# A change to a kernel

A Trainium2 kernel in raw Bass for eight cores. Each change is traced through the code before it is run; then its result is given, and at the end why.

## The inputs

From the reference program:

~~~python
D_MODEL = 1024
BATCH = 2
SEQ = 16384
DEPTH = 2
DEC_BATCH = 8
DEC_SEQ = 16
PAST_LEN = 1024
CHUNK = 64
WINDOW = 128
N_WIN_CHUNKS = WINDOW // CHUNK
HEAD_DIM = 64
N_Q_HEADS = 8
N_KV_HEADS = 2
GROUP = N_Q_HEADS // N_KV_HEADS
ATTN_WIDTH = N_Q_HEADS * HEAD_DIM
KV_WIDTH = N_KV_HEADS * HEAD_DIM
POOL_WINDOWS = (2, 4, 8, 16)
N_POOL_GROUPS = 4
POOL_WIDTH = 512
POOL_GROUP_DIM = POOL_WIDTH // N_POOL_GROUPS
POOL_MAXW = max(POOL_WINDOWS)
POOL_HIST = POOL_MAXW - 1
N_BRANCHES = 2
IN_WIDTH = ATTN_WIDTH + 2 * KV_WIDTH + POOL_WIDTH + N_BRANCHES * D_MODEL
D_FF = 2816
CONV_WIDTH = 3
CONV_HIST = CONV_WIDTH - 1
EPS = 1e-6
NEG_INF = -1e30
kernel_name = "hybrid_streaming_swa_pool_convffn_step"
def setup_inputs(seed: int = 0) -> dict:
    key = jax.random.key(seed)
    ks = jax.random.split(key, 24)
    def nrm(k, shape, scale):
        return jax.random.normal(k, shape, jnp.float32) * scale
    return {
        'x_prompt': nrm(ks[0], (BATCH, SEQ, D_MODEL), 1.0),
        'x_sample': nrm(ks[1], (DEC_BATCH, DEC_SEQ, D_MODEL), 1.0),
        'cache_k': nrm(ks[2], (DEPTH, DEC_BATCH, WINDOW, N_KV_HEADS, HEAD_DIM), 1.0),
        'cache_v': nrm(ks[3], (DEPTH, DEC_BATCH, WINDOW, N_KV_HEADS, HEAD_DIM), 1.0),
        'state_pool': nrm(ks[4], (DEPTH, DEC_BATCH, POOL_HIST, POOL_WIDTH), 1.0),
        'state_conv': nrm(ks[5], (DEPTH, DEC_BATCH, CONV_HIST, 2 * D_FF), 1.0),
        'norm_mix': 1.0 + nrm(ks[6], (DEPTH, D_MODEL), 0.05),
        'w_in': nrm(ks[7], (DEPTH, D_MODEL, IN_WIDTH), D_MODEL ** -0.5),
        'q_norm': 1.0 + nrm(ks[8], (DEPTH, HEAD_DIM), 0.05),
        'k_norm': 1.0 + nrm(ks[9], (DEPTH, HEAD_DIM), 0.05),
        'sinks': nrm(ks[10], (DEPTH, N_Q_HEADS), 1.0),
        'w_pool': nrm(ks[11], (DEPTH, N_POOL_GROUPS, POOL_GROUP_DIM, POOL_GROUP_DIM), POOL_GROUP_DIM ** -0.5),
        'pool_scale': 1.0 + nrm(ks[12], (DEPTH, POOL_WIDTH), 0.05),
        'w_br_attn': nrm(ks[13], (DEPTH, ATTN_WIDTH, D_MODEL), ATTN_WIDTH ** -0.5),
        'w_br_pool': nrm(ks[14], (DEPTH, POOL_WIDTH, D_MODEL), POOL_WIDTH ** -0.5),
        'gate_bias': nrm(ks[15], (DEPTH, N_BRANCHES, D_MODEL), 0.01),
        'w_out': nrm(ks[16], (DEPTH, D_MODEL, D_MODEL), D_MODEL ** -0.5),
        'norm_ffn': 1.0 + nrm(ks[17], (DEPTH, D_MODEL), 0.05),
        'w_up': nrm(ks[18], (DEPTH, D_MODEL, 2 * D_FF), D_MODEL ** -0.5),
        'conv_w': nrm(ks[19], (DEPTH, CONV_WIDTH, 2 * D_FF), CONV_WIDTH ** -0.5),
        'conv_b': nrm(ks[20], (DEPTH, 2 * D_FF), 0.01),
        'w_down': nrm(ks[21], (DEPTH, D_FF, D_MODEL), D_FF ** -0.5),
    }
~~~

## The kernel

This version passes the check below. Parts that the changes do not touch are left out, as marked.

~~~python
from contextlib import ExitStack
import numpy as np
import concourse.bass as bass
import concourse.mybir as mybir
from concourse.bass_utils import run_bass_kernel_spmd
F32 = mybir.dt.float32
BF16 = mybir.dt.bfloat16
ACTF = mybir.ActivationFunctionType
ALU = mybir.AluOpType
NCORES = 8
D = 1024
KT = 8
OWN = 4096
HALO = 384
TS = 16
TP = HALO + OWN
TT = TP + TS
EPS = 1e-6
DFF = 2816
NCH = 44
NJ = 22
PVL = 222
NXS = 4
NFG = 9
FW = 480
N0 = HALO + TS
NE = 194 + TS
MIX_UNITS = [("kv", 2048), ("q", 4096), ("pin", 4096), ("eg0", 4096), ("eg1", 4096), ("eg2", 4096), ("eg3", 4096),
             ("bra", 4096), ("brp", 4096), ("out0", 4096), ("out1", 4096)]
FFN_UNITS = [(f"up{f}", 4096) for f in range(11)] + [(f"dn{u}", 4096 if u < 5 else 2048) for u in range(6)]
UNITS = MIX_UNITS + FFN_UNITS
SIZE = dict(UNITS)
NU = len(UNITS)
UIDX = {n: i for i, (n, _) in enumerate(UNITS)}
OFF_G = [0, 8]
OFF_GB = 16
OFF_PS = 32
OFF_CW = [36, 80, 124]
OFF_CB = 168
OFF_GQ = 212
OFF_GK = 213
OFF_SK = 214
class Banks:
    def __init__(self, n=8):
        self.n = n
        self.clock = 0
        self.rel = {b: b - n for b in range(n)}
        self.busy = set()
        self.old = {}
    def get(self):
        b = min((b for b in range(self.n) if b not in self.busy), key=lambda x: self.rel[x])
        self.busy.add(b)
        return b
    def pair(self):
        c = [b for b in range(0, self.n, 2) if b not in self.busy and b + 1 not in self.busy]
        if not c:
            c = [b for b in range(self.n - 1) if b not in self.busy and b + 1 not in self.busy]
        b = min(c, key=lambda x: max(self.rel[x], self.rel[x + 1]))
        self.busy |= {b, b + 1}
        return b
    def put(self, *bs):
        for b in bs:
            self.clock += 1
            self.busy.discard(b)
            self.rel[b] = self.clock
# ... lines 66 to 71 left out
def mixer_groups(l):
# ... lines 73 to 82 left out
    g.f0 = None if l == 0 else 2
    gs.append(g)
    t = HALO if l == 0 else HALO + 128
    for i in range(1, 9):
# ... lines 87 to 93 left out
        t += g.N
        gs.append(g)
    assert t == TP
    return gs
def ffn_groups(l):
# ... lines 99 to 103 left out
    for i in range(NFG):
# ... lines 105 to 114 left out
        if g.samp:
            g.nsegs.append((g.n + 4, g.n + 4 + TS, TP))
            g.osegs.append((g.n + 2, g.n + 2 + TS, TP))
        g.zero = (g.n + 2, g.n + 4) if g.samp else None
        t += g.n
        gs.append(g)
    assert t == TP
    return gs
class Slots:
    def __init__(self):
        self.n = 0
        self.ends = {}
    def take(self, ended_by, slot=None):
        if slot is None:
            slot = self.n % NXS
            self.n += 1
        prev = self.ends.get(slot)
        self.ends[slot] = (f"xs{slot}", ended_by) if ended_by[0] == "st" else ("dve_xn", ended_by)
        return slot, prev
def order_of_work(mg, fg, nm):
    sl = Slots()
    out = []
    add = out.append
    ncast = [0]
    def cast():
        if ncast[0] < len(CASTS):
            add(("cast", ncast[0]))
            ncast[0] += 1
    def load(J, p, slot=None):
        J.slot[p], prev = sl.take((J.k, 2 * p + 1), slot)
        add(("load", J, p, prev))
    def rload(g, p, slot=None):
        g.slot[p], prev = sl.take(("st", g.k, p), slot)
        add(("rload", g, p, prev))
    def loads(J):
        for p in range(4):
            load(J, p)
    def scales(J):
        add(("root", J))
        for p in range(4):
            add(("scale", J, p))
    def projections(G, pooled=True):
        vs = [("v", G, t) for t in list(range(len(G.tiles))) + (["s"] if G.samp else [])]
        def p(j):
            return [("pin", G, j), ("win", G, j)] if pooled else []
        def d(j):
            return [("dT", G, j)] if pooled else []
        def q(c):
            return [("qk", G, c), ("sq", G, c)]
        return [q("k") + ([] if pooled else vs), p(3) + q(0) + [("rms", G, "k")], p(2) + q(1) + [("rms", G, 0)], p(1) + q(2) + [("rms", G, 1)] + d(3),
                q(3) + [("rms", G, 2)] + p(0), (vs[:2] if pooled else []) + [("rms", G, 3)] + (vs[2:] if pooled else []), d(2) + d(1) + d(0)
                + ([("pins", G)] if G.samp else []) + [("state", G)]]
    def att(G):
        n = len(G.att)
        steps = [[] for _ in range(2 * n + 1)]
        for a in range(n):
            steps[2 * a].append(("S", G, a))
            steps[2 * a + 1].append(("PV", G, a))
            steps[2 * a + 2].insert(0, ("T", G, a))
        return steps
    def att_close(*Gs):
        A = [(G, a) for G in Gs for a in range(len(G.att))]
        steps = []
        for i in range(len(A) + 2):
            steps.append(([("T",) + A[i - 2]] if 0 <= i - 2 < len(A) else []) + ([("PV",) + A[i - 1]] if 0 <= i - 1 < len(A) else [])
                         + ([("S",) + A[i]] if i < len(A) else []))
        return steps
    def mixer(l, i, steps):
        G, last = mg[l][i], i == 8
        job = nm[l, "f", 0] if last else nm[l, "m", i + 2] if 1 <= i <= 6 else None
        steps = list(steps)
        if last:
            for n in ("up0", "up1", "up2"):
                add(("wload", l, n))
        if job is not None:
            loads(job)
        for m in range(KT):
            add(("E", G, m))
            if steps:
                out.extend(steps.pop(0))
            if m in (1, 3, 5) and 1 <= i <= 7:
                cast()
            if job is not None:
                if 1 <= m <= 4:
                    add(("stat", job, m - 1))
                if m == 5:
                    add(("fold2", job))
                if m == 6:
                    add(("fold3", job))
            if last and m in (1, 3, 5):
                add(("wload", l, f"up{(m + 5) // 2}"))
                add(("wload", l, f"up{(m + 11) // 2}"))
        if last:
            add(("wload", l, "up9"))
            add(("wload", l, "up10"))
        if job is not None:
            scales(job)
        for p in range(4):
            rload(G, p)
        add(("F", G, 0, 0))
        while steps:
            out.extend(steps.pop(0))
        add(("F", G, 0, 1))
        for c in range(4):
            add(("Fx", G, c))
        add(("F", G, 1, 0))
        for c in range(4, 8):
            add(("Fx", G, c))
    def ffn_up(l, g, mid):
        for j in range(NJ):
            add(("up", g, j, 0))
            add(("up", g, j, 1))
            if j > 0:
                add(("gelu", g, j - 1))
            mid(j)
        add(("gelu", g, NJ - 1))
        if g.last or g.samp:
            add(("cstate", g))
    def ffn_down(l, g, job):
        add(("dn", g, 0, 0, 16))
        if job is not None:
            scales(job)
        for c in range(1, 4):
            add(("dn", g, c, 0, 16))
        for c in range(4):
            add(("dn", g, c, 16, NJ))
        for p in range(4):
            rload(g, p)
        for c in range(4):
            add(("dnx", g, c))
        for c in range(4, 8):
            add(("dn", g, c, 0, NJ))
        for c in range(4, 8):
            add(("dnx", g, c))
    def head():
        G0, G1, G2 = mg[0][0:3]
        n0, n1, n2 = (nm[0, "m", i] for i in range(3))
        for p in range(4):
            add(("x2k", n0, p))
        scales(n0)
        add(("xe", G0))
        for p in range(4):
            add(("x2k", n1, p))
        out.extend([("qk", G0, "k"), ("root", n1), ("sq", G0, "k"), ("scale", n1, 0)])
        out.extend([("v", G0, t) for t in (0, 1, 2, "s")])
        out.extend([("scale", n1, 1), ("scale", n1, 2), ("scale", n1, 3), ("rms", G0, "k")])
        for p in range(4):
            load(n2, p)
        for c in range(4):
            out.extend([("qk", G0, c), ("sq", G0, c)] + ([("rms", G0, c - 1)] if c else []))
        out.extend([("qk", G1, "k"), ("sq", G1, "k"), ("rms", G0, 3), ("v", G1, 0), ("v", G1, 1), ("rms", G1, "k"), ("v", G1, 2), ("v", G1, 3)])
        steps = att_close(G0)
        add(("wpt", 0))
        for c in range(4):
            out.extend([("qk", G1, c), ("sq", G1, c)] + ([("rms", G1, c - 1)] if c else []))
            out.extend(steps.pop(0))
            add(("stat", n2, c))
        for j in (3, 2, 1, 0):
            out.extend([("pin", G0, j), ("win", G0, j)])
            if j == 3:
                add(("rms", G1, 3))
        out.extend(steps.pop(0))
        add(("fold2", n2))
        steps = att_close(G1)
        for j in (3, 2, 1):
            out.extend([("pin", G1, j), ("win", G1, j)])
            out.extend(steps.pop(0))
            add(("dT", G0, j))
        add(("fold3", n2))
        scales(n2)
        add(("dT", G0, 0))
        out.extend([("qk", G2, "k"), ("sq", G2, "k"), ("dT", G1, 3)])
        out.extend([("v", G2, 0), ("v", G2, 1), ("rms", G2, "k"), ("v", G2, 2), ("v", G2, 3)])
        for c in range(4):
            out.extend([("qk", G2, c), ("sq", G2, c)] + ([("rms", G2, c - 1)] if c else []))
            if steps:
                out.extend(steps.pop(0))
            if c == 0:
                out.extend([("pin", G1, 0), ("win", G1, 0)])
            if c:
                add(("dT", G1, 3 - c))
        out.extend([("pins", G0), ("state", G0)])
        for j in (3, 2, 1):
            out.extend([("pin", G2, j), ("win", G2, j)])
            if j == 3:
                add(("rms", G2, 3))
        for f in range(4):
            add(("fold", 0, f))
        out.extend([("dT", G2, 3), ("pin", G2, 0), ("win", G2, 0)] + [("dT", G2, j) for j in (2, 1, 0)])
        return steps
    def change():
        g = fg[0][8]
        G0, G1, G2 = mg[1][0:3]
        n0, n1, n2 = (nm[1, "m", i] for i in range(3))
        def mid(j):
            if j == 0:
                loads(n1)
            if 1 <= j <= 4:
                add(("stat", n1, j - 1))
            if j == 6:
                add(("fold2", n1))
            if j == 7:
                add(("fold3", n1))
            if j == 8:
                scales(n1)
            if j == 10:
                loads(n0)
            if j in (11, 13, 15, 17):
                add(("stat", n0, (j - 11) // 2))
            if j == 18:
                add(("fold2", n0))
            if j == 19:
                add(("fold3", n0))
            if j in (3, 5, 7):
                add(("wload", 1, {3: "kv", 5: "q", 7: "pin"}[j]))
            if j == 13:
                add(("exp", 1))
        ffn_up(0, g, mid)
        add(("tables", 1))
        scales(n0)
        load(n2, 0, 4)
        load(n2, 1, 5)
        for p in projections(G1, False):
            out.extend(p)
        for c in range(4):
            add(("dn", g, c, 0, NJ))
        rload(g, 0, 0)
        rload(g, 1, 1)
        load(n2, 2, 2)
        load(n2, 3, 3)
        for c in range(4):
            add(("dnx", g, c))
        add(("xe", G0))
        for p in projections(G0):
            out.extend(p)
        for p in range(4):
            if p < 3:
                add(("pin", G1, 3 - p))
            add(("stat", n2, p))
        add(("wpt", 1))
        steps = att_close(G0, G1)
        for c in range(4, 8):
            add(("dn", g, c, 0, 11))
            out.extend(steps.pop(0))
            if c == 4:
                add(("fold2", n2))
            if c == 5:
                rload(g, 2, 0)
                rload(g, 3, 1)
            if c == 6:
                add(("fold3", n2))
                out.extend([("win", G1, 3), ("win", G1, 2), ("win", G1, 1)])
            add(("dn", g, c, 11, NJ))
        for c in range(4, 8):
            add(("dnx", g, c))
        scales(n2)
        for n in ("eg0", "brp", "bra", "eg1", "out0", "eg2", "eg3", "out1"):
            add(("wload", 1, n))
        add(("dT", G1, 3))
        *parts, rest = projections(G2)
        for p in parts:
            if p[0][0:2] == ("pin", G2):
                if p[0][2] == 3:
                    out.extend([("dT", G1, 2), ("pin", G1, 0), ("win", G1, 0)])
                if p[0][2] == 2:
                    add(("dT", G1, 1))
                if p[0][2] == 1:
                    add(("dT", G1, 0))
            out.extend(p)
            if steps:
                out.extend(steps.pop(0))
        while steps:
            out.extend(steps.pop(0))
        for f in range(4):
            add(("fold", 1, f))
        out.extend(rest)
    for l in range(2):
        begun = head() if l == 0 else []
        for i in range(9):
            steps = begun if i == 0 else att(mg[l][i + 1]) if i < 8 else []
            mixer(l, i, steps)
            if 1 <= i <= 6:
                for p in projections(mg[l][i + 2]):
                    out.extend(p)
        add(("corr", l))
        for g in fg[l]:
# ... lines 401 to 404 left out
            def mid(j):
# ... lines 406 to 409 left out
                if job is not None:
                    if j == 9:
                        loads(job)
                    if j in (11, 13, 15, 17):
                        add(("stat", job, (j - 11) // 2))
                    if j == 18:
                        add(("fold2", job))
                    if j == 20:
                        add(("fold3", job))
            ffn_up(l, g, mid)
            ffn_down(l, g, job)
    return out
CASTS = [(0, n) for n, _ in FFN_UNITS] + [(1, n) for n, _ in UNITS]
BASE = 16512
END = 229344
def build(marks, final):
    nc = bass.Bass("TRN2", target_bir_lowering=False)
    def din(name, shape, dt=F32):
        return nc.dram_tensor(name, list(shape), dt, kind="ExternalInput").ap()
    def dout(name, shape, dt=F32):
        return nc.dram_tensor(name, list(shape), dt, kind="ExternalOutput").ap()
    xT = din("xT", [KT, 128, TT])
    x0p = din("x0p", [4, 128, 2, N0])
    wun = din("wun", [2 * NU, 128, 4096])
    wpt_d = din("wpt", [2, 128, 512])
    pvec = din("pvec", [128, 2 * PVL])
    expA_d = din("expA", [128, 8, 128])
# ... lines 437 to 455 left out
    xm = [nc.dram_tensor(f"xm{l}", [KT, 128, TT], F32, kind="Internal").ap() for l in range(2)]
    x1 = nc.dram_tensor("x1", [KT, 128, TT], F32, kind="Internal").ap()
    wb = nc.dram_tensor("wb", [2 * NU, 128, 4096], BF16, kind="Internal").ap()
    with ExitStack() as es:
        off = {}
        def tile(name, shape, dt, at_):
            n = (int(np.prod(shape[1:])) * (4 if dt == F32 else 2) + 31) // 32 * 32
            off[name] = (at_, at_ + n)
            assert at_ + n <= END, name
            return nc.alloc_sbuf_tensor_at(name, list(shape), dt, offset=at_)
        top = [BASE]
        def sb(name, shape, dt):
            t = tile(name, shape, dt, top[0])
            top[0] = off[name][1]
            return t
# ... lines 471 to 491 left out
        def mixw(n):
            wt[n] = sb("w_" + n, [128, SIZE[n]], BF16)
        mixw("kv")
        mixw("q")
        mixw("pin")
        xn1 = sb("xn1", [128, KT, 512], BF16)
        dT1 = sb("dT1", [128, 4, 512], BF16)
        aT1 = sb("aT1", [128, 4, 512], BF16)
        expAB = [sb(f"exp{i}", [128, 8, 128], F32) for i in range(2)]
        PT = [sb(f"PT{i}", [128, 2, 1024], BF16) for i in range(2)]
        pinb = [sb(f"pinb{i}", [128, 528], F32) for i in range(3)]
        win = [sb(f"win{i}", [128, 528], F32) for i in range(2)]
        atok = [sb(f"atok{i}", [128, 512], BF16) for i in range(2)]
        kT = [sb(f"kT{i}", [128, 512], BF16) for i in range(2)]
        Vw = [sb(f"Vw{i}", [128, 4, 2, 66], BF16) for i in range(2)]
        wpt = sb("wpt_s", [128, 512], BF16)
        kcache = sb("kcache", [128, 128], BF16)
        Vcache = sb("Vcache", [128, 2, 66], BF16)
# ... lines 510 to 538 left out
        M = off["mixT"][0]
        onesf = tile("onesf", [128, 128], F32, off["aT0"][0])
        srt = [tile(f"srt{i}", [128, 512], F32, off[f"tg0{i}"][0]) for i in range(2)]
        sq = [tile(f"sq{i}", [128, 512], BF16, off[f"tg1{i}"][0]) for i in range(2)]
        wraw = tile("wraw", [128, 512], F32, off["atok0"][0])
        xst = [tile("xst0", [128, KT, N0], F32, M + 8192 - KT * N0 * 4), tile("xst1", [128, KT, 512], F32, off["w_out0"][0])]
# ... lines 545 to 559 left out
        psb = es.enter_context(nc.psum_tensor("psb", [128, 8, 512], F32))
        def pvc(l, o, n=1):
            return pv[:, l * PVL + o: l * PVL + o + n]
        def wv(n, k):
            return wt[n][:, 0:SIZE[n]].rearrange("p (k c) -> p k c", k=k)
        mg = [mixer_groups(l) for l in range(2)]
        fg = [ffn_groups(l) for l in range(2)]
        xn, aT, dT = [xn0, xn1], [aT0, aT1], [dT0, dT1]
        for l in range(2):
            for g in mg[l]:
# ... lines 570 to 573 left out
                g.off = g.qo = 0
                g.eA, g.eD, g.eM, g.q = aT[b], dT[b], mixT, qT
                if g.i == 0:
                    g.off = g.qo = g.C0
                    g.eX, g.eD, g.eM, g.q = xE, dE, mixE, qE
                    g.kx, g.vx = kg0, Vg0
                else:
                    g.kx, g.vx = kT[b], Vw[b]
                    if g.i == 1:
                        g.q = q1[l]
                g.att = []
                for t, c in enumerate(g.tiles):
                    q0 = max(g.C0 - c, 0)
                    if q0 >= 128 or (g.i == 0 and t == 0):
# ... lines 588 to 590 left out
                    else:
                        p = mg[l][g.i - 1]
                        kp, vp = p.kx[:, p.PE - 128:p.PE], p.vx[:, len(p.tiles) - 1]
                    g.att.append((c + q0, 128 - q0, q0, 128, kp, vp, g.kx[:, c:c + 128], g.vx[:, t]))
                if g.samp:
                    g.att.append((g.samp, TS, 0, TS, kcache[:, :], Vcache[:, :, :], kg0[:, g.samp:g.samp + TS], Vsam[:, :, :]))
            for g in fg[l]:
                g.slot = {}
        nm = {}
        for l in range(2):
            for g in mg[l]:
                J = nm[l, "m", g.i] = Norm()
# ... lines 603 to 605 left out
            for g in fg[l]:
                J = nm[l, "f", g.i] = Norm()
# ... lines 608 to 615 left out
        AG = order_of_work(mg, fg, nm)
        dram = {"xT": xT, "x1": x1, "xm0": xm[0], "xm1": xm[1]}
        def stored_by(src, t, n):
            if src == "xT":
                return []
            gs, segs = (mg[int(src[2])], "rsegs") if src[1] == "m" else (fg[0], "osegs")
            return [g for g in gs for (a, b, u) in (g.rsegs if segs == "rsegs" else g.osegs) if u < t + n and t < u + b - a]
        def rows(x, p, t, n):
            return x[2 * p:2 * p + 2, :, t:t + n].rearrange("k p t -> p k t")
        sems, value, bank = {}, {}, {}
        def sem(name):
            if name not in sems:
                sems[name] = es.enter_context(nc.semaphore(name))
            return sems[name]
        def up(name, key, n=1):
            value[name] = value.get(name, 0) + n
            marks[name, key] = value[name]
            return sem(name), n
        def at(name, key):
            assert not final or (name, key) in marks, (name, key)
            return sem(name), marks.get((name, key), 0)
        sq_turn = {it[1:]: i for i, it in enumerate([it for it in AG if it[0] == "sq"])}
        sq_at = list(sq_turn)
        pin_turn = {it[1:]: i for i, it in enumerate([it for it in AG if it[0] == "pin"])}
        pin_at = list(pin_turn)
        pb_at = [x for x in pin_at if x[0] is not mg[0][0]]
        pb_turn = {x: i for i, x in enumerate(pb_at)}
        def pin_tile(G, j):
            return pq0[:, j, :] if G is mg[0][0] else pinb[pb_turn[G, j] % 3]
        att_turn = {it[1:]: i for i, it in enumerate([it for it in AG if it[0] == "S"])}
        mix_turn = {it[1:]: i for i, it in enumerate([it for it in AG if it[0] == "E"])}
        mix_at = list(mix_turn)
        G0_, GL = mg[0][0], mg[0][8]
        def span_of(G, c):
            return 0 if c == "k" else G.C0
        def flat(G):
            return G.i < 3
        PB = Banks()
        def pe(e):
            def take(key, *ended):
                b = PB.get()
                bank[key] = b
                old = PB.old.get(b)
                PB.old[b] = ended
                return b, old
            def sum_squares(J, kk):
                e.wait_ge(*at("dve_x2" if J.keep == 0 and kk % 2 else "act_x2", (J.k, kk)))
                e.matmul(out=psb[:, bank["n", J.k], J.A:J.B], lhsT=onesf[:, :], rhs=sqx[kk % 3][:, J.A:J.B],
                         start=kk == 0, stop=kk == 7).then_inc(*up("pe_x2", (J.k, kk)))
            e.wait_ge(*at("dve_const", 0))
            for it in AG:
# ... lines 667 to 676 left out
                elif k == "root" and G.keep is None:
# ... lines 678 to 681 left out
                    e.matmul(out=psb[:, b, G.A:G.B], lhsT=ones[:, :], rhs=nhl[:, 0, G.A:G.B],
                             start=True, stop=True).then_inc(*up("pe_norm", G.k))
                elif k == "scale" and it[2] == 3:
                    PB.put(bank["n", G.k])
                elif k == "qk":
                    c = it[2]
                    n = "kv" if c == "k" else "q"
                    w, col, a = wv(n, 8), 0 if c == "k" else 128 * c, span_of(G, c)
                    b, old = take(("qk", G.k, c), "dve_qk", (G.k, c))
                    if old:
                        e.wait_ge(*at(*old))
# ... lines 693 to 699 left out
                    X, O = (G.X, 0) if c == "k" else (G.eX, G.off)
# ... lines 701 to 708 left out
                    if c == "k" and G is G0_:
                        sum_squares(mg[0][1].J, KT - 1)
                elif k == "rms":
                    c = it[2]
                    a, s = span_of(G, c), sq_turn[G, c] % 2
                    b, old = take(("rms", G.k, c), "act_ln", (G.k, c))
                    if old:
                        e.wait_ge(*at(*old))
                    e.wait_ge(*at("act_sq", (G.k, c)))
                    e.matmul(out=psb[:, b, a:G.N], lhsT=bones[:, :], rhs=sq[s][:, a:G.N],
                             start=True, stop=True).then_inc(*up("pe_rms", (G.k, c)))
                    PB.put(b)
                    PB.put(bank["qk", G.k, c])
                elif k == "v":
                    t = it[2]
# ... lines 724 to 732 left out
                    PB.put(b)
                elif k == "pin":
                    j = it[2]
                    a = 0 if G.own else G.C0 - 16
                    w = wv("pin", 8)
                    name = "dve_dT" if not flat(G) else "act_pinS" if G.samp else "act_pin"
                    b, old = take(("pin", G.k, j), name, (G.k, j))
                    if old:
                        e.wait_ge(*at(*old))
# ... lines 742 to 750 left out
                    if flat(G):
                        PB.put(b)
                elif k == "dT":
                    if not flat(G):
                        PB.put(bank["pin", G.k, it[2]])
                elif k == "S":
                    a = it[2]
                    col, n, q0, nkc, kp, vp, kc, vc = G.att[a]
                    if a == 0:
                        e.wait_ge(*at("dve_qk", (G.k, 3)))
                    if nkc == TS:
                        e.wait_ge(*at("kcache", G.l))
                    for X, (kx, nk) in enumerate(((kp, 128), (kc, nkc))):
                        b = PB.pair()
                        bank["s", G.k, a, X] = b
# ... lines 766 to 774 left out
                        PB.put(b, b + 1)
                elif k == "PV":
                    a = it[2]
                    col, n, q0, nkc, kp, vp, kc, vc = G.att[a]
                    pi = att_turn[G, a] % 2
                    b = PB.pair()
# ... lines 781 to 785 left out
                    if a == 0:
                        e.wait_ge(*at("dve_v", (G.k, "s" if G.samp else len(G.tiles) - 1)))
                        if G.i < 2:
                            e.wait_ge(*at("pool_ones", G.l))
# ... lines 790 to 800 left out
                elif k == "T":
                    a = it[2]
                    n, pi = G.att[a][1], att_turn[G, a] % 2
                    b, old = take(("t", G.k, a), "dve_aT", (G.k, a))
                    if old:
# ... lines 806 to 814 left out
                elif k == "fold":
# ... lines 816 to 820 left out
                    for h in range(2):
                        b, old = take(("fo", l, f, h), "dve_br" if h else "act_br", (l, f))
                        if old:
                            e.wait_ge(*at(*old))
                        e.matmul(out=psb[:, b, :], lhsT=wpt[:, f * 128:(f + 1) * 128], rhs=br[:, f, h * 512:(h + 1) * 512],
                                 start=True, stop=True).then_inc(*up("pe_fold", (l, f, h)))
                        PB.put(b)
                elif k == "E":
# ... lines 829 to 836 left out
                    for a in range(2):
                        b, old = take(("g", G.k, m, a), "act_tanh", (G.k, m, a))
                        bg.append(b)
                        if old:
                            e.wait_ge(*at(*old))
# ... lines 842 to 846 left out
                    for a in (1, 0):
                        b, old = take(("y", G.k, m, a), "dve_mix" if a else "dve_y0", (G.k, m))
                        bg.append(b)
                        if old:
                            e.wait_ge(*at(*old))
# ... lines 852 to 858 left out
                        if m == 0 and a == 0:
                            e.wait_ge(*at("dve_aT", (G.k, len(G.att) - 1)))
                            if G.i == 0:
                                e.wait_ge(*at(f"w{G.l}_bra", G.l))
# ... lines 863 to 925 left out
        def act(e):
# ... lines 927 to 933 left out
            for it in AG:
                k, G = it[0], it[1]
                if k == "x2k":
# ... lines 937 to 945 left out
                    before = ("pe_x2", (J.k, 7))
                elif k == "stat":
                    J, p = it[1:]
                    s = J.slot[p]
# ... lines 950 to 955 left out
                    for h in range(2):
# ... lines 957 to 960 left out
                        e.activation(out=sqx[b][:, J.A:J.B], in_=xs[s][:, h, J.A:J.B],
                                     func=ACTF.Square).then_inc(*up("act_x2", (J.k, kk)))
                elif k == "fold2":
                    e.wait_ge(*at(f"{G.adds}_x2s", (G.k, 7)))
                    for h in range(2):
                        e.activation(out=sqx[1][64 - h * 64:128 - h * 64, G.A:G.B], in_=sqx[0][h * 64:64 + h * 64, G.A:G.B],
                                     func=ACTF.Copy).then_inc(*up("act_fold", (G.k, h)))
                elif k == "fold3":
                    e.wait_ge(*at(f"{G.adds}_hl", (G.k, "sub")))
                    e.activation(out=nhl[0:64, 0, G.A:G.B], in_=nhl[0:64, 1, G.A:G.B],
                                 func=ACTF.Copy).then_inc(*up("act_hl", G.k))
                elif k == "root":
# ... lines 973 to 975 left out
                    else:
                        e.wait_ge(*at("pe_x2", (G.k, 7)))
                    e.activation(out=o, in_=o, func=ACTF.Ln, bias=epst[:, 0:1], scale=1.0).then_inc(*up("act_nl", G.k))
                    e.wait_ge(*at("act_nl", G.k))
                    e.activation(out=o, in_=o, func=ACTF.Exp, scale=-0.5).then_inc(*up("act_root", G.k))
                elif k == "sq":
                    c = it[2]
                    a, n = span_of(G, c), sq_turn[G, c]
# ... lines 984 to 990 left out
                    e.wait_ge(*at("pe_qk", (G.k, c)))
                    e.activation(out=sq[n % 2][:, a:G.N], in_=psb[:, bank["qk", G.k, c], a:G.N],
                                 func=ACTF.Square).then_inc(*up("act_sq", (G.k, c)))
                elif k == "rms":
                    c = it[2]
                    a, n = span_of(G, c), sq_turn[G, c]
# ... lines 997 to 999 left out
                    r = srt[n % 2][:, a:G.N]
                    e.activation(out=r, in_=psb[:, bank["rms", G.k, c], a:G.N], func=ACTF.Ln, bias=epst[:, 0:1],
                                 scale=1.0).then_inc(*up("act_ln", (G.k, c)))
                    e.wait_ge(*at("act_ln", (G.k, c)))
                    e.activation(out=r, in_=r, func=ACTF.Exp, scale=-0.5).then_inc(*up("act_rt", (G.k, c)))
                elif k == "pin":
                    j = it[2]
                    pb, b = pin_tile(G, j), bank["pin", G.k, j]
                    if pb_turn.get((G, j), 0) >= 3:
                        P, pj = pb_at[pb_turn[G, j] - 3]
# ... lines 1010 to 1014 left out
                    else:
# ... lines 1016 to 1019 left out
                        e.activation(out=pS0[:, j, 16:32], in_=psb[:, b, G.samp:G.samp + TS],
                                     func=ACTF.Copy).then_inc(*up("act_pinS", (G.k, j)))
                elif k == "wpt" and G == 0:
                    for l in range(2):
                        e.wait_ge(*at("c_pv", l))
                        e.activation(out=esink[:, l * 8:(l + 1) * 8], in_=pvc(l, OFF_SK, 8), func=ACTF.Exp).then_inc(*up("act_sink", l))
                elif k == "S":
                    a = it[2]
                    n, nkc = G.att[a][1], G.att[a][3]
                    for X, nk in ((0, 128), (1, nkc)):
                        b = bank["s", G.k, a, X]
                        o = psb[0:nk, b:b + 2, 0:4 * n]
                        e.wait_ge(*at("pe_s", (G.k, a, X)))
                        e.activation(out=o, in_=o, func=ACTF.Exp, scale=0.125).then_inc(*up("act_exp", (G.k, a, X)))
                elif k == "fold":
                    l, f = it[1:]
# ... lines 1036 to 1038 left out
                elif k == "E":
# ... lines 1040 to 1048 left out
                    for a in range(2):
                        e.wait_ge(*at("pe_gate", (G.k, m, a)))
                        c = G.l * 16 + a * 8 + m
                        e.activation(out=tg[a][n % 2][:, G.C0:G.N], in_=psb[:, bank["g", G.k, m, a], G.C0:G.N], func=ACTF.Tanh,
                                     bias=hgb[:, c:c + 1], scale=0.5).then_inc(*up("act_tanh", (G.k, m, a)))
                elif k == "up":
                    j, h = it[2:]
# ... lines 1056 to 1061 left out
                    e.activation(out=(uv if h else ug)[n % 3][:, 0:G.NN], in_=psb[:, b, 2:G.NP], func=ACTF.Identity,
                                 bias=pvc(G.l, OFF_CB + c), scale=pvc(G.l, OFF_CW[2] + c)).then_inc(*up("act_ev", (G.k, j, h)))
                    if G.last or G.samp:
                        if j == 0 and h == 0 and G.l == 1:
# ... lines 1066 to 1075 left out
                elif k == "wload":
# ... lines 1077 to 1087 left out
                    elif n == "dn0":
                        e.wait_ge(*at("pe_out", (mg[l][8].k, 7)))
                    elif n in ("kv", "q", "pin"):
                        e.wait_ge(*at("pe_up", ("0f8", {"kv": 1, "q": 3, "pin": 5}[n], 1)))
                    elif n == "eg0":
                        e.wait_ge(*at("dve_xn", (mg[1][2].k, 3)))
# ... lines 1094 to 1103 left out
        norm_before = {}
        js = [it[1] for it in AG if it[0] == "fold2"]
        for a, b in zip(js, js[1:]):
            norm_before[b] = a
        def add_squares(e, J, p):
            for h in range(2):
                kk = 2 * p + h
                if kk == 0:
                    continue
                e.wait_ge(*at("act_x2", (J.k, kk)))
                if kk > 1:
                    e.wait_ge(*at(f"{J.adds}_x2s", (J.k, kk - 1)))
                e.tensor_tensor(out=sqx[0][:, J.A:J.B], in0=sqx[0][:, J.A:J.B], in1=sqx[1 + kk % 2][:, J.A:J.B],
                                op=ALU.add).then_inc(*up(f"{J.adds}_x2s", (J.k, kk)))
        def halves_of_sum(e, J):
            A, B = J.A, J.B
            e.wait_ge(*at("act_fold", (J.k, 1)))
            e.tensor_tensor(out=sqx[0][:, A:B], in0=sqx[0][:, A:B], in1=sqx[1][:, A:B],
                            op=ALU.add).then_inc(*up(f"{J.adds}_hl", (J.k, "sum")))
            if J in norm_before:
                e.wait_ge(*at("pe_norm", norm_before[J].k))
            e.wait_ge(*at(f"{J.adds}_hl", (J.k, "sum")))
            e.tensor_copy(out=nhl[:, 1, A:B], in_=sqx[0][:, A:B]).then_inc(*up(f"{J.adds}_hl", (J.k, "high")))
            e.wait_ge(*at(f"{J.adds}_hl", (J.k, "high")))
            e.tensor_tensor(out=nhl[:, 0, A:B], in0=sqx[0][:, A:B], in1=nhl[:, 1, A:B],
                            op=ALU.subtract).then_inc(*up(f"{J.adds}_hl", (J.k, "sub")))
        def dve(e):
# ... lines 1131 to 1138 left out
            for it in AG:
                k, G = it[0], it[1]
                if k == "x2k" and G.keep == 0:
# ... lines 1142 to 1147 left out
                    e.tensor_tensor(out=sqx[kk % 3][:, J.A:J.B], in0=x, in1=x, op=ALU.mult).then_inc(*up("dve_x2", (J.k, kk)))
                elif k == "scale":
                    J, p = it[1:]
                    if p == 0:
# ... lines 1152 to 1160 left out
                    for h in range(2):
                        kk = 2 * p + h
                        e.scalar_tensor_tensor(out=J.dst[:, kk, J.A:J.B], in0=X[:, o + h, J.A:J.B], scalar=pvc(J.l, OFF_G[J.ni] + kk),
                                               in1=psb[:, bank["n", J.k], J.A:J.B], op0=ALU.mult, op1=ALU.mult).then_inc(
                            *up("dve_xn", (J.k, kk)))
                elif k == "stat" and G.adds == "dve":
                    add_squares(e, G, it[2])
                elif k == "fold2" and G.adds == "dve":
                    halves_of_sum(e, G)
                elif k == "xe":
                    e.wait_ge(*at("dve_xn", (G.k, 7)))
                    e.tensor_copy(out=xE[:, :, 0:G.N - G.C0], in_=G.X[:, :, G.C0:G.N]).then_inc(*up("dve_xe", G.k))
                elif k == "rms":
                    c = it[2]
                    r, b = srt[sq_turn[G, c] % 2], bank["qk", G.k, c]
                    if c == "k" and G.i >= 3:
                        P = mg[G.l][G.i - 1]
                        e.wait_ge(*at("pe_s", (P.k, len(P.att) - 1, 1)))
                    if c == "k" and G.l == 1 and (G.samp or G.last):
                        e.wait_ge(*at("st_kn" if G.samp else "st_kp", 0))
                    e.wait_ge(*at("act_rt", (G.k, c)))
                    to = []
                    if c == "k" and G.samp:
                        to.append((G.samp, G.N, kn32s[:, :]))
                    if c == "k" and G.last:
                        to.append((384, 512, kn32p[:, :]))
                    to.append((0, G.N, G.kx[:, 0:G.N]) if c == "k" else (G.C0, G.N, G.q[:, c, G.C0 - G.qo:G.N - G.qo]))
                    for (lo, hi, dst) in to:
                        ins = e.scalar_tensor_tensor(out=dst, in0=psb[:, b, lo:hi], scalar=pvc(G.l, OFF_GK if c == "k" else OFF_GQ),
                                                     in1=r[:, lo:hi], op0=ALU.mult, op1=ALU.mult)
                    ins.then_inc(*up("dve_qk", (G.k, c)))
                elif k == "v":
# ... lines 1193 to 1195 left out
                    if t == 0 and G.i >= 3:
                        P = mg[G.l][G.i - 1]
                        e.wait_ge(*at("pe_pv", (P.k, len(P.att) - 1)))
                    if t == "s" or (G.last and t == 3):
                        if (G.l, t) != (0, "s"):
# ... lines 1201 to 1205 left out
                    e.tensor_copy(out=dst, in_=src.rearrange("p (g d) -> p g d", g=2)).then_inc(*up("dve_v", (G.k, t)))
                elif k == "dT":
                    j = it[2]
                    n = G.N if G.own else G.PE - G.C0
                    pb, cur = pin_tile(G, j), win[win_last[G, j]]
                    src = pb[:, 16:16 + n] if flat(G) else psb[:, bank["pin", G.k, j], 0:n]
                    o = G.eD[:, j, G.C0 - G.off:G.PE - G.off]
                    e.wait_ge(*at("pool_win", (G.k, j, j)))
# ... lines 1214 to 1226 left out
                elif k == "pins":
# ... lines 1228 to 1244 left out
                    ins.then_inc(*up("dve_pins", G.k))
                elif k == "wpt":
                    l = it[1]
                    e.wait_ge(*at("c_wpt", l))
                    for g in range(4):
                        ins = e.tensor_scalar(out=wpt[:, g * 128:(g + 1) * 128], in0=wraw[:, g * 128:(g + 1) * 128],
                                              scalar1=pvc(l, OFF_PS + g), scalar2=None, op0=ALU.mult)
                    ins.then_inc(*up("dve_wpt", l))
# ... lines 1253 to 1258 left out
                elif k == "S":
                    a = it[2]
                    col, n, q0, nkc = G.att[a][0:4]
                    pi = att_turn[G, a] % 2
                    if a == 0 and G.i < 2:
# ... lines 1264 to 1272 left out
                elif k == "PV":
                    a = it[2]
                    n, pi, b = G.att[a][1], att_turn[G, a] % 2, bank["pv", G.k, a]
                    O = psb[0:n, b:b + 2, 0:260].rearrange("p g (h e) -> p g h e", h=4)
                    if a == 0 and G.l == 0 and G.i == 0:
# ... lines 1278 to 1288 left out
                elif k == "T":
                    a = it[2]
                    col, n = G.att[a][0:2]
                    o = psb[:, bank["t", G.k, a], :].bitcast(BF16).rearrange("p (k t) -> p k t", k=8)
                    e.wait_ge(*at("pe_t", (G.k, a)))
# ... lines 1294 to 1341 left out
                elif k == "dnx":
# ... lines 1343 to 1349 left out
                    if G.samp:
                        cuts.append((G.n + 2, G.NN))
                    if h == 0:
                        e.wait_ge(*at(f"xs{s}", ("rl", G.k, p)))
# ... lines 1354 to 1363 left out
        for (G, j) in pin_at:
            win_first[G, j] = 1 - z
            z = win_last[G, j] = (1 - z + j) % 2
        def first_load(e, n, parts=1):
            h = SIZE[n] // parts
            for i in range(parts):
                e.dma_start(out=wt[n][:, i * h:(i + 1) * h], in_=wun[UIDX[n], :, i * h:(i + 1) * h]).then_inc(*up(f"w0_{n}_{'ab'[i]}" if parts > 1 else "w0_" + n, 0, 16))
        def pool(e):
# ... lines 1372 to 1384 left out
            e.wait_ge(*at("xs0", ("ld", mg[0][2].k, 0)))
            first_load(e, "pin", 2)
            for n in ("brp", "eg0", "bra", "eg1", "eg2", "eg3"):
                first_load(e, n)
            e.wait_ge(*at("dve_xn", (mg[0][1].k, 7)))
            first_load(e, "out0")
            for it in AG:
                k, G = it[0], it[1]
                if k == "load" and G.zero is not None:
# ... lines 1394 to 1396 left out
                    e.memset(xs[J.slot[p]][:, :, J.zero[0]:J.zero[1]], 0.0).then_inc(*up("pool_zero", (J.k, p)))
                elif k == "stat" and G.adds == "pool":
                    add_squares(e, G, it[2])
                elif k == "fold2" and G.adds == "pool":
                    halves_of_sum(e, G)
                elif k == "win":
# ... lines 1403 to 1405 left out
                    if G.own:
                        P = mg[G.l][G.i - 1]
# ... lines 1408 to 1415 left out
                    for s in range(j + 1):
# ... lines 1417 to 1426 left out
                        if s > 0:
                            e.wait_ge(*at("pool_win", (G.k, j, s - 1)))
                        e.tensor_tensor(out=win[z][:, lo:16 + n], in0=cur[:, lo:16 + n], in1=cur[:, lo - d:16 + n - d],
                                        op=ALU.add).then_inc(*up("pool_win", (G.k, j, s)))
                        cur, z = win[z], 1 - z
                    if G.l == 1 and G.i == 0 and j == 3:
                        e.wait_ge(*at("st_ph", 0))
                    e.tensor_copy(out=phist[:, j, :], in_=pb[:, n:n + 16]).then_inc(*up("pool_ph", (G.k, j)))
                elif k == "E" and G.l == 0 and G.i == 0 and it[2] == 0:
                    e.wait_ge(*at("pe_s", (mg[0][1].k, len(mg[0][1].att) - 1, 1)))
                    e.wait_ge(*at("dve_dT", (G.k, 0)))
                    first_load(e, "out1")
# ... lines 1439 to 1482 left out
        def sp(e):
# ... lines 1484 to 1496 left out
            for it in AG:
                k, G = it[0], it[1]
                if k == "load":
                    J, p, prev = it[1:]
                    s = J.slot[p]
                    if J.k == "0m2" and p == 0:
                        e.wait_ge(*at("w0_q_a", 0))
                        for i, d in enumerate((expA_d, expB_d)):
                            e.dma_start(out=expAB[i][:], in_=d).then_inc(*up(f"exp{i}", 0, 16))
                    if prev:
# ... lines 1507 to 1575 left out
                elif k == "exp":
                    e.wait_ge(*at("pe_up", ("0f8", 11, 1)))
                    for i, d in enumerate((expA_d, expB_d)):
                        e.dma_start(out=expAB[i][:], in_=d).then_inc(*up(f"exp{i}", 1, 16))
                elif k == "tables":
# ... lines 1581 to 1591 left out
def build_nc():
    marks = {}
    build(marks, False)
    return build(marks, True)
def _fm(a, k):
    C = a.shape[1]
    return np.ascontiguousarray(a.reshape(k, 128, C).transpose(1, 0, 2)).reshape(128, k * C)
def _pack_units(w_in, w_br_attn, w_br_pool, w_out, w_up, w_down):
    out = np.zeros((2 * NU, 128, 4096), np.float32)
    def put(l, n, a):
        out[l * NU + UIDX[n], :, 0:a.shape[1]] = a
    for l in range(2):
# ... lines 1604 to 1606 left out
        put(l, "q", _fm(q, 8))
        put(l, "pin", _fm(wi[:, 768:1280], 8))
        for mp in range(4):
            g0 = wi[:, 1280 + mp * 256: 1280 + (mp + 1) * 256]
# ... lines 1611 to 1640 left out
def _const_tables():
# ... lines 1642 to 1652 left out
    t = np.arange(16)
    for g, w in enumerate((2, 4, 8, 16)):
        inv_any[:, g, :] = 1.0 / w
        inv_first[:, g, :] = 1.0 / np.minimum(t + 1, w)
    return expA, expB, ident, inv_any, inv_first
_NC_CACHE = {}
def kernel(x_prompt, x_sample, cache_k, cache_v, state_pool, state_conv,
# ... lines 1660 to 1663 left out
    wun = _pack_units(f(w_in), f(w_br_attn), f(w_br_pool), f(w_out), f(w_up), f(w_down))
    wpt = np.ascontiguousarray(f(w_pool).transpose(0, 3, 1, 2)).reshape(2, 128, 512)
    pvt = _pack_vec(f(norm_mix), f(norm_ffn), f(gate_bias), f(pool_scale), f(conv_w), f(conv_b), f(q_norm), f(k_norm), f(sinks))
    expA, expB, ident, inv_any, inv_first = _const_tables()
    B = x_prompt.shape[0]
    in_maps = []
    for c in range(NCORES):
# ... lines 1671 to 1678 left out
        sph[:, :, :, 1:16] = state_pool[:, c].reshape(2, 15, 4, 128).transpose(0, 3, 2, 1)
        in_maps.append({
            "xT": xT.reshape(KT, 128, TT), "wun": wun, "wpt": wpt, "pvec": pvt, "expA": expA, "expB": expB,
            "invc": inv_first if qt == 0 else inv_any, "ident": ident,
            "x0p": np.ascontiguousarray(np.concatenate([xT[:, 0:HALO], xT[:, TP:]], 1).reshape(4, 2, 128, HALO + TS).transpose(0, 2, 1, 3)),
# ... lines 1684 to 1693 left out
    R = res.results
    y_prompt = np.zeros((B, 4 * OWN, D), np.float32)
    y_sample = []
    for c in range(NCORES):
        b, qt = c // 4, c % 4
        y = R[c]["yT"].reshape(D, OWN + TS)
        y_prompt[b, qt * OWN:(qt + 1) * OWN] = y[:, 0:OWN].T
        y_sample.append(y[:, OWN:].T)
    y_sample = np.stack(y_sample, 0)
    def kfix(a):
        return np.ascontiguousarray(a.transpose(0, 2, 1)).reshape(2, a.shape[2], 2, 64)
    def pfix(a):
        return np.ascontiguousarray(a[:, :, :, 1:16].transpose(0, 3, 2, 1)).reshape(2, 15, 512)
    def cfix(a):
        return np.ascontiguousarray(a.transpose(0, 3, 2, 1)).reshape(2, 2, NCH * 128)
# ... lines 1709 to 1721 left out
~~~

## The check

Each version is built for the chip and then run in the instruction-level simulator with its race detector on. The run must end, and the outputs must be finite and agree with the reference within bounds. A version can fail by a data race, a semaphore race, a deadlock, NaN or inf, wrong values, a read of memory that it has not written, or a refusal by the build. The simulator fills memory that was never written with NaN and refuses most reads of bytes that still belong to an earlier tile.

## Change 1, to the kernel above

~~~diff
--- before.py
+++ after.py
@@ -179,6 +179,14 @@
             steps.append(([("T",) + A[i - 2]] if 0 <= i - 2 < len(A) else []) + ([("PV",) + A[i - 1]] if 0 <= i - 1 < len(A) else [])
                          + ([("S",) + A[i]] if i < len(A) else []))
         return steps
+    def att_wide(*Gs):
+        A = [(G, a) for G in Gs for a in range(len(G.att))]
+        steps = [[] for _ in range(2 * len(A) + 2)]
+        for i, t in enumerate(A):
+            steps[2 * i].append(("S",) + t)
+            steps[2 * i + 2].insert(0, ("PV",) + t)
+            steps[2 * i + 3].append(("T",) + t)
+        return steps
     def mixer(l, i, steps):
         G, last = mg[l][i], i == 8
         job = nm[l, "f", 0] if last else nm[l, "m", i + 2] if 1 <= i <= 6 else None
@@ -257,50 +265,48 @@
             add(("x2k", n1, p))
         out.extend([("qk", G0, "k"), ("root", n1), ("sq", G0, "k"), ("scale", n1, 0)])
         out.extend([("v", G0, t) for t in (0, 1, 2, "s")])
-        out.extend([("scale", n1, 1), ("scale", n1, 2), ("scale", n1, 3), ("rms", G0, "k")])
+        out.extend([("scale", n1, 1), ("scale", n1, 2), ("rms", G0, "k")])
         for p in range(4):
             load(n2, p)
         for c in range(4):
             out.extend([("qk", G0, c), ("sq", G0, c)] + ([("rms", G0, c - 1)] if c else []))
-        out.extend([("qk", G1, "k"), ("sq", G1, "k"), ("rms", G0, 3), ("v", G1, 0), ("v", G1, 1), ("rms", G1, "k"), ("v", G1, 2), ("v", G1, 3)])
-        steps = att_close(G0)
-        add(("wpt", 0))
-        for c in range(4):
-            out.extend([("qk", G1, c), ("sq", G1, c)] + ([("rms", G1, c - 1)] if c else []))
-            out.extend(steps.pop(0))
-            add(("stat", n2, c))
-        for j in (3, 2, 1, 0):
-            out.extend([("pin", G0, j), ("win", G0, j)])
-            if j == 3:
-                add(("rms", G1, 3))
-        out.extend(steps.pop(0))
-        add(("fold2", n2))
-        steps = att_close(G1)
-        for j in (3, 2, 1):
-            out.extend([("pin", G1, j), ("win", G1, j)])
-            out.extend(steps.pop(0))
-            add(("dT", G0, j))
-        add(("fold3", n2))
-        scales(n2)
-        add(("dT", G0, 0))
-        out.extend([("qk", G2, "k"), ("sq", G2, "k"), ("dT", G1, 3)])
-        out.extend([("v", G2, 0), ("v", G2, 1), ("rms", G2, "k"), ("v", G2, 2), ("v", G2, 3)])
-        for c in range(4):
-            out.extend([("qk", G2, c), ("sq", G2, c)] + ([("rms", G2, c - 1)] if c else []))
+        out.extend([("scale", n1, 3), ("qk", G1, "k"), ("sq", G1, "k"), ("rms", G0, 3), ("v", G1, 0), ("v", G1, 1), ("rms", G1, "k"),
+                    ("v", G1, 2), ("v", G1, 3), ("wpt", 0)])
+        steps = att_wide(G0, G1)
+        def piece(*stages):
+            out.extend(stages)
             if steps:
                 out.extend(steps.pop(0))
+        piece(("qk", G1, 0), ("sq", G1, 0))
+        for c in range(1, 4):
+            piece(("qk", G1, c), ("sq", G1, c), ("rms", G1, c - 1), ("stat", n2, c - 1))
+        piece(("pin", G0, 3), ("win", G0, 3), ("rms", G1, 3), ("pin", G0, 2), ("win", G0, 2), ("stat", n2, 3))
+        piece(("pin", G0, 1), ("win", G0, 1), ("pin", G0, 0), ("win", G0, 0))
+        add(("fold2", n2))
+        for j in (3, 2, 1):
+            if j == 1:
+                add(("fold3", n2))
+            piece(("pin", G1, j), ("win", G1, j))
+            add(("dT", G0, j))
+        add(("dT", G0, 0))
+        scales(n2)
+        piece(("qk", G2, "k"), ("sq", G2, "k"))
+        piece(("v", G2, 0), ("v", G2, 1), ("rms", G2, "k"), ("v", G2, 2), ("v", G2, 3), ("dT", G1, 3))
+        for c in range(4):
+            piece(("qk", G2, c), ("sq", G2, c), *([("rms", G2, c - 1)] if c else []))
             if c == 0:
                 out.extend([("pin", G1, 0), ("win", G1, 0)])
             if c:
                 add(("dT", G1, 3 - c))
         out.extend([("pins", G0), ("state", G0)])
         for j in (3, 2, 1):
-            out.extend([("pin", G2, j), ("win", G2, j)])
-            if j == 3:
-                add(("rms", G2, 3))
+            piece(("pin", G2, j), ("win", G2, j), *([("rms", G2, 3)] if j == 3 else []))
         for f in range(4):
             add(("fold", 0, f))
-        out.extend([("dT", G2, 3), ("pin", G2, 0), ("win", G2, 0)] + [("dT", G2, j) for j in (2, 1, 0)])
+        out.extend([("dT", G2, 3), ("pin", G2, 0), ("win", G2, 0)])
+        steps += [[]] * (3 - len(steps))
+        for j in (2, 1, 0):
+            steps[2 - j] = steps[2 - j] + [("dT", G2, j)]
         return steps
     def change():
         g = fg[0][8]
~~~

### Trace

1. The diff in order.
 - A new helper `att_wide`: for flat index i it puts S at step 2i, PV at 2i+2 and T at 2i+3. It touches PT, atok and the PSUM banks of S, PV and T.
 - `("scale", n1, 3)` moves from before `("rms", G0, "k")` to after the four G0 `qk` items. It touches bank `("n", n1)`, xn1 and `dve_xn`.
 - `("wpt", 0)` keeps its place in the order and is now written in the list.
 - `att_close(G0)` and `att_close(G1)` become one `att_wide(G0, G1)` run through `piece`.
 - `stat n2` p = 0..2 goes with qk G1 1..3. p = 3 goes behind win G0 3 and win G0 2.
 - `fold2 n2` follows win G0 0, and `fold3 n2` comes before pin G1 1.
 - `scales(n2)` comes after dT G0 0, and dT G1 3 after the v items of G2.
 - The attention of G1 stretches to the pins of G2.
 - dT G2 2, 1, 0 move into the returned steps, so they run between the E items of G0.

2. Do the steps get used up? `NE = 194 + TS` with N0 = 400 gives C0 = 190. If tile 0 is skipped, G0 has three attention units (n = 66, 128, 16). This agrees with the five `att_close(G0)` steps the old head popped. G1 has four units, so A has 7 entries and 16 steps. The pieces are 1 + 3 + 2 + 3 + 1 + 1 + 4 + 3 = 18, and `if steps` guards the last two. The list is then empty and is padded to three entries. `steps[2 - j] = steps[2 - j] + [...]` builds new lists, so the shared `[]` is not altered. mixer(0, 0) emits dT G2 2, 1, 0 after E 0, 1, 2. Nothing is lost.

3. Are PT and atok safe with the wider spacing? Step 2i+2 holds PV i, then S i+1. Step 2i+3 holds T i, and step 2i+4 holds PV i+1, then S i+2. S i+2 reuses PT[i % 2] after PV i, and PV i+2 reuses atok[i % 2] after T i. The items keep the order the old schedule needed, and `att_turn` is recomputed from AG.

4. Can `PB.pair()` run out? Bank `n1` is held until scale 3, across the G0 projections, with at most two `qk` banks and one short-lived rms or v bank. No S has run by then. During attention at most one or two `qk` banks are held. S gives back each pair inside its own item, and the n2 bank lives only from root to scale 3. Eight banks suffice.

5. Does the later scale n1 3 block anything? Pool waits `dve_xn (mg[0][1].k, 7)` before `first_load(e, "out0")` and only then enters its AG loop. The DVE items ahead of scale n1 3 are rms G0 k, 0, 1, 2. They need PE and ACT, and no printed line makes them need a Pool AG item. xst1, which shares bytes with w_out0, is still read before out0 lands. qk G1 k follows scale n1 3. This closes.

6. Buffers of G2: rms G2 k writes kT[b] and v writes Vw[b], while G1 is still in attention. G1 has the other parity, and G0 has kg0 and Vg0. G1's queries are in `q1`, G0's in qE and G2's in qT. xn0 is rewritten by scales n2 only after every G0 pin item. The pinb ring of three also holds: pin G1 0 needs dT G1 3, pin G2 3 needs dT G1 2, and pin G2 0 needs dT G2 3. Each of these comes earlier in AG.

7. The win buffers: `win_first[G, j] = 1 - z` and `z = win_last[G, j] = (1 - z + j) % 2`, with `cur, z = win[z], 1 - z` in each of the j+1 passes. With L the last buffer of (G0, 3), win G0 2 writes 1−L at s = 0 and L at s = 1. DVE's dT G0 3 reads `win[win_last[G, j]]`, which is L. Pool must therefore stand inside win G0 2 until `dve_dT (G0, 3)`. The wait itself is among the left-out `pool` lines, but a passing race-checked kernel needs it.

8. What stands behind win G0 2 on Pool now? The new piece is `("pin", G0, 3), ("win", G0, 3), ("rms", G1, 3), ("pin", G0, 2), ("win", G0, 2), ("stat", n2, 3)`. In the old order all four stats came before the first win. If n2's `adds` is "pool", then `add_squares` for kk = 6, 7 is queued behind the blocked win.

9. Who needs those sums? ACT at `fold2` runs `e.wait_ge(*at(f"{G.adds}_x2s", (G.k, 7)))`. ACT is one in-order queue (the Trainium skill's page on TensorE calls it strict FIFO). So the exps and pin copies after fold2 wait too: pin G1 3, then S 3 in step 6.

10. Can DVE reach dT G0 3 first? Piece indices: 0 has S0, 2 has PV0 S1, 3 has T0, 4 has PV1 S2, 5 has T1. Then comes fold2, then piece 6 (pin G1 3, win G1 3, PV2, S3), then dT G0 3. DVE's S3 needs the exp result, which ACT issues after fold2. The cycle is: ACT fold2 → Pool stat 3 → Pool win G0 2 → DVE dT G0 3 → DVE S3 → ACT exp S3 → ACT fold2. It is fixed by program order and independent of timing.

11. Is n2 on Pool? The assignment of `adds` is left out. The printed order in `change()` emits win G1 3, 2, 1 only after `fold3 n2`, apart from their pins. Only Pool adds make such a delay necessary, because dT G1 3 stands behind scales n2. The old head also had every stat ahead of the wins and fold3 after dT G0 3, 2, 1. Both fit Pool adds. With DVE adds, stat 3 and fold2 depend on ACT alone and the cycle vanishes.

12. fold3 at j == 1: Pool's fold2 needs win G0 0, which needs win G0 1 and so dT G0 2. That dT is emitted before fold3, so this move by itself closes.

13. Weighing: PSUM, PT, pinb and the moved scale close. The one strong finding is stat n2 3 behind win G0 2, a certain deadlock if n2's sums are added on Pool, which the order of the passing code suggests. The forecast is a hang, with the unseen `adds` line as the main doubt.

Verdict before the run: it deadlocks (chance of passing: 28 in 100).

### Result

The version deadlocked.

~~~text
DeadlockException: Deadlock detected!
simulate(): machine quiescent with 5 timeline(s) still parked — deadlock:
  Core 0: PL waits for DVE, DVE waits for ACT, ACT waits for PL.
  Core 0: PL is stuck at I-35027 (EventSemaphore, just before kernel.py:1435): dve_dT (Sem140) is 0 and must be >= 1. DVE I-28276 (TensorScalarPtr, kernel.py:1230) would add 1, but comes 5 instructions after I-28271, where DVE is stuck; 71 more instructions would add to it.
  Core 0: DVE is stuck at I-28271 (EventSemaphore, just before kernel.py:1275): act_exp (Sem201) is 6 and must be >= 7. ACT I-21801 (Activation, kernel.py:1039) would add 1, but comes 6 instructions after I-21795, where ACT is stuck; 131 more instructions would add to it.
  Core 0: ACT is stuck at I-21795 (EventSemaphore, just before kernel.py:972): pool_x2s (Sem204) is 5 and must be >= 7. PL I-35035 (TensorTensor, kernel.py:1122) would add 1, but comes 8 instructions after I-35027, where PL is stuck; 232 more instructions would add to it.
  Core 0: SP is stuck at I-38264 (EventSemaphore, just before kernel.py:1557): dve_pss (Sem241) is 0 and must be >= 1. DVE I-28381 (TensorCopy, kernel.py:1239) would add 1, but comes 110 instructions after I-28271, where DVE is stuck; 1 more instruction would add to it.
  Core 0: PE is stuck at I-570 (EventSemaphore, just before kernel.py:818): act_pin (Sem130) is 4 and must be >= 5. ACT I-21799 (Activation, kernel.py:1020) would add 1, but comes 4 instructions after I-21795, where ACT is stuck; 67 more instructions would add to it.
~~~

## Trying a fix

Steps 8 to 10 found this. ACT at `fold2` has `pool_x2s` 5 of 7; the missing adds, kk = 6 and 7, stand behind PL's `dve_dT` wait, while DVE lacks `act_exp` 7. `("stat", n2, 3)` must precede the wins of G0.

~~~diff
--- before.py
+++ after.py
@@ -281,5 +281,5 @@
         for c in range(1, 4):
             piece(("qk", G1, c), ("sq", G1, c), ("rms", G1, c - 1), ("stat", n2, c - 1))
-        piece(("pin", G0, 3), ("win", G0, 3), ("rms", G1, 3), ("pin", G0, 2), ("win", G0, 2), ("stat", n2, 3))
+        piece(("stat", n2, 3), ("pin", G0, 3), ("win", G0, 3), ("rms", G1, 3), ("pin", G0, 2), ("win", G0, 2))
         piece(("pin", G0, 1), ("win", G0, 1), ("pin", G0, 0), ("win", G0, 0))
         add(("fold2", n2))
~~~

Pool now makes both adds before any win, so ACT passes `fold2`, issues the exp of S 3, and DVE reaches dT G0 3. Of the dT items, Pool's own `fold2` then needs only dT G0 3 and dT G0 2, both ahead of `fold3`. No bank or buffer is added. The main risk is a hidden fault further on, likely around `fold3` or the dT items of G2 moved between the E items, whose left-out waits the first run never reached. Chance of passing: 78 in 100.

The patched version passed the check.

The run confirms that `fold2`, `fold3` and the later dT items close; the patched version was not run on a chip. The patch cures the fault and gives up only stat 3's place behind the wins. The cause's "must precede the wins of G0" is too strong: a place between `("win", G0, 3)` and `("win", G0, 2)` should serve too. The forecast's dT needs of Pool's `fold2` were guessed from left-out waits.

## Why change 1 failed

In-order queues that wait on one another in a ring never move again, whatever the timing. The rule comes from the code's waits and the message. The Trainium skill's TensorE page calls the ACT, DVE and per-Q7 Pool queues strict FIFO, so a chip would likely hang as well (not run). The same adds and waits stand in the starting kernel, where all four stats preceded the first win.

The trace in hindsight. The forecast was right. Steps 8 to 10 decided it, and they hold. Step 2's count of three G0 units, four G1 units, 16 steps and 18 pieces holds as well, and it puts S3 in piece 6.

Step 7 rested on a left-out wait, and the stalled `dve_dT` supports it. Step 11 inferred the Pool adds from the order of items, since the `adds` line is not printed; `pool_x2s` settles it, so the doubt weighed in step 13 is gone.

Step 12's view that the move of fold3 closes is borne out: the patched version keeps that move and passes. It also keeps the spacing of the attention units, the later scale n1 3 and the dT items of G2 between the E items.

To carry over. When items are reordered in one list that several in-order engines walk, follow each engine's own subsequence: an add moved behind an item that waits on another engine also delays everyone who waits for that add.
